# Reordering the phases of the FFN up-projection's seven-product block scheme across neighbouring units

A Trainium2 kernel in Tile, reviewed for correctness before it was run.

## The reference

~~~python
import math
import jax, jax.numpy as jnp
from jax import lax
import numpy as np
D_MODEL = 1024
BATCH = 1
SEQ = 1024
DEPTH = 2
MIX_W = D_MODEL
SSD_HEAD_DIM = 64
SSD_INNER = MIX_W // 2
SSD_HEADS = SSD_INNER // SSD_HEAD_DIM
SSD_GROUPS = 2
SSD_HPG = SSD_HEADS // SSD_GROUPS
SSD_STATE = 128
SSD_CONV_K = 4
SSD_CHUNK = 256
SSD_CONV_CH = SSD_INNER + 2 * SSD_GROUPS * SSD_STATE
SSD_PROJ_W = SSD_INNER + SSD_CONV_CH + SSD_HEADS
POOL_W = MIX_W // 4
POOL_WINDOWS = (2, 4, 8, 16)
POOL_GROUPS = len(POOL_WINDOWS)
POOL_CH = POOL_W // POOL_GROUPS
ATT_HEAD_DIM = 64
ATT_W = MIX_W - SSD_INNER - POOL_W
ATT_HEADS = ATT_W // ATT_HEAD_DIM
ATT_PATTERNS = ((128, 1), (512, 4), (2048, 16))
ATT_BLOCK = 128
ROT_DIM = ATT_HEAD_DIM // 4
ROPE_THETA = 500000.0
IN_W = SSD_PROJ_W + POOL_W + 3 * ATT_W
FFN_DIM = 2816
FFN_CONV_K = 3
NORM_EPS = 1e-6
kernel_name = "hybrid_ssd_pool_dilated_attn_trunk"
F32 = jnp.float32
def rmsnorm(x, g):
    xf = x.astype(F32)
    y = xf * lax.rsqrt(jnp.mean(xf * xf, axis=-1, keepdims=True) + NORM_EPS)
    return (y * g.astype(F32)).astype(x.dtype)
def causal_dwconv(x, w, b):
    k, ch = w.shape
    y = lax.conv_general_dilated(x, w.astype(x.dtype)[:, None, :], window_strides=(1,),
                                 padding=[(k - 1, 0)], dimension_numbers=("NWC", "WIO", "NWC"),
                                 feature_group_count=ch)
    return y + b.astype(x.dtype)
def ssd_chunked(xs, da, bm, cm):
    b, s, g, j, p = xs.shape
    n = bm.shape[-1]
    pad = (-s) % SSD_CHUNK
    sp = s + pad
    nc = sp // SSD_CHUNK
    q = SSD_CHUNK
    xs = jnp.pad(xs, ((0, 0), (0, pad), (0, 0), (0, 0), (0, 0))).reshape(b, nc, q, g, j, p)
    da = jnp.pad(da, ((0, 0), (0, pad), (0, 0), (0, 0))).reshape(b, nc, q, g, j)
    bm = jnp.pad(bm, ((0, 0), (0, pad), (0, 0), (0, 0))).reshape(b, nc, q, g, n)
    cm = jnp.pad(cm, ((0, 0), (0, pad), (0, 0), (0, 0))).reshape(b, nc, q, g, n)
    a_cum = jnp.cumsum(da, axis=2)
    acs = jnp.moveaxis(a_cum, 2, -1)
    seg = acs[..., :, None] - acs[..., None, :]
    causal = jnp.tril(jnp.ones((q, q), dtype=bool))
    lmat = jnp.exp(jnp.where(causal, seg, -jnp.inf))
    cb = jnp.einsum("bclgn,bcsgn->bcgls", cm, bm)
    y_diag = jnp.einsum("bcgjls,bcsgjp->bclgjp", cb[:, :, :, None] * lmat, xs)
    decay_states = jnp.exp(a_cum[:, :, -1:] - a_cum)
    states = jnp.einsum("bclgn,bclgj,bclgjp->bcgjpn", bm, decay_states, xs)
    chunk_decay = jnp.exp(a_cum[:, :, -1])
    def step(h, inp):
        st, dec = inp
        return h * dec[..., None, None] + st, h
    h0 = jnp.zeros((b, g, j, p, n), xs.dtype)
    _, h_in = lax.scan(step, h0, (jnp.moveaxis(states, 1, 0), jnp.moveaxis(chunk_decay, 1, 0)))
    h_in = jnp.moveaxis(h_in, 0, 1)
    y_off = jnp.einsum("bclgn,bcgjpn,bclgj->bclgjp", cm, h_in, jnp.exp(a_cum))
    return (y_diag + y_off).reshape(b, sp, g, j, p)[:, :s]
def ssd_mixer(p_in, conv_w, conv_b, dt_bias, a_log, d_skip, norm_g):
    b, s, _ = p_in.shape
    z = p_in[..., :SSD_INNER].astype(F32)
    xbc = p_in[..., SSD_INNER:SSD_INNER + SSD_CONV_CH]
    dt = p_in[..., SSD_INNER + SSD_CONV_CH:].astype(F32)
    xbc = jax.nn.silu(causal_dwconv(xbc, conv_w, conv_b)).astype(F32)
    xs = xbc[..., :SSD_INNER].reshape(b, s, SSD_GROUPS, SSD_HPG, SSD_HEAD_DIM)
    bm = xbc[..., SSD_INNER:SSD_INNER + SSD_GROUPS * SSD_STATE].reshape(b, s, SSD_GROUPS, SSD_STATE)
    cm = xbc[..., SSD_INNER + SSD_GROUPS * SSD_STATE:].reshape(b, s, SSD_GROUPS, SSD_STATE)
    dt = jax.nn.softplus(dt + dt_bias.astype(F32)).reshape(b, s, SSD_GROUPS, SSD_HPG)
    a = -jnp.exp(a_log.astype(F32)).reshape(SSD_GROUPS, SSD_HPG)
    y = ssd_chunked(xs * dt[..., None], dt * a, bm, cm)
    y = y + d_skip.astype(F32).reshape(SSD_GROUPS, SSD_HPG, 1) * xs
    y = y.reshape(b, s, SSD_GROUPS, SSD_HPG * SSD_HEAD_DIM) * jax.nn.silu(z).reshape(b, s, SSD_GROUPS, -1)
    y = y * lax.rsqrt(jnp.mean(y * y, axis=-1, keepdims=True) + NORM_EPS)
    y = y * norm_g.astype(F32).reshape(SSD_GROUPS, -1)
    return y.reshape(b, s, SSD_INNER)
def pool_mixer(u, pool_w, pool_scale):
    b, s, _ = u.shape
    u = u.astype(F32).reshape(b, s, POOL_GROUPS, POOL_CH)
    cs = jnp.cumsum(u, axis=1)
    outs = []
    for gi, w in enumerate(POOL_WINDOWS):
        cg = cs[:, :, gi]
        lag = jnp.pad(cg, ((0, 0), (w, 0), (0, 0)))[:, :s]
        cnt = jnp.minimum(jnp.arange(1, s + 1), w).astype(F32)[None, :, None]
        outs.append((cg - lag) / cnt)
    pooled = jnp.stack(outs, axis=2)
    y = jnp.einsum("bsgc,gcd->bsgd", pooled - u, pool_w.astype(F32))
    return y.reshape(b, s, POOL_W) * pool_scale.astype(F32)
def partial_rope(t, cos, sin):
    half = ROT_DIM // 2
    t1, t2 = t[..., :half], t[..., half:ROT_DIM]
    c, s = cos[:, :, None], sin[:, :, None]
    return jnp.concatenate([t1 * c - t2 * s, t2 * c + t1 * s, t[..., ROT_DIM:]], axis=-1)
def dilated_branch(q, k, v, window, dilation):
    b, s, h, e = q.shape
    L = s // dilation
    steps = window // dilation
    n_prev = -(-steps // ATT_BLOCK)
    nb = -(-L // ATT_BLOCK)
    lp = nb * ATT_BLOCK
    def strided(t):
        t = t.reshape(b, L, dilation, h, e).transpose(0, 2, 3, 1, 4)
        t = jnp.pad(t, ((0, 0), (0, 0), (0, 0), (0, lp - L), (0, 0)))
        return t.reshape(b, dilation, h, nb, ATT_BLOCK, e)
    def band(t):
        tp = jnp.pad(t, ((0, 0), (0, 0), (0, 0), (n_prev, 0), (0, 0), (0, 0)))
        return jnp.concatenate([tp[:, :, :, j:j + nb] for j in range(n_prev + 1)], axis=4)
    qb, kb, vb = strided(q), strided(k), strided(v)
    kband, vband = band(kb), band(vb)
    sc = jnp.einsum("bdhnqe,bdhnke->bdhnqk", qb, kband) * (e ** -0.5)
    qi = jnp.arange(ATT_BLOCK)[:, None] + n_prev * ATT_BLOCK
    kj = jnp.arange((n_prev + 1) * ATT_BLOCK)[None, :]
    rel = qi - kj
    kpos = jnp.arange(nb)[:, None, None] * ATT_BLOCK + kj[None] - n_prev * ATT_BLOCK
    valid = (rel >= 0) & (rel <= steps) & (kpos >= 0)
    sc = jnp.where(valid, sc, -jnp.inf)
    m = jnp.max(sc, axis=-1, keepdims=True)
    p = jnp.exp(sc - m)
    l = jnp.sum(p, axis=-1)
    o = jnp.einsum("bdhnqk,bdhnke->bdhnqe", p, vband) / l[..., None]
    lse = m[..., 0] + jnp.log(l)
    o = o.reshape(b, dilation, h, lp, e)[:, :, :, :L].transpose(0, 3, 1, 2, 4).reshape(b, s, h, e)
    lse = lse.reshape(b, dilation, h, lp)[..., :L].transpose(0, 3, 1, 2).reshape(b, s, h)
    return o, lse
def dilated_attention(qkv, cos, sin):
    b, s, _ = qkv.shape
    qkv = qkv.astype(F32)
    q = partial_rope(qkv[..., :ATT_W].reshape(b, s, ATT_HEADS, ATT_HEAD_DIM), cos, sin)
    k = partial_rope(qkv[..., ATT_W:2 * ATT_W].reshape(b, s, ATT_HEADS, ATT_HEAD_DIM), cos, sin)
    v = qkv[..., 2 * ATT_W:].reshape(b, s, ATT_HEADS, ATT_HEAD_DIM)
    outs, lses = [], []
    for window, dilation in ATT_PATTERNS:
        o, lse = dilated_branch(q, k, v, window, dilation)
        outs.append(o)
        lses.append(lse)
    wts = jax.nn.softmax(jnp.stack(lses, axis=0), axis=0)
    o = jnp.einsum("rbsh,rbshe->bshe", wts, jnp.stack(outs, axis=0))
    return o.reshape(b, s, ATT_W)
def conv_ffn(h, up, conv_w, conv_b, down):
    hid = causal_dwconv(h @ up, conv_w, conv_b)
    g, u = jnp.split(hid, 2, axis=-1)
    return (jax.nn.silu(g) * u) @ down
def setup_inputs(seed: int = 0) -> dict:
    key = jax.random.key(seed)
    ks = jax.random.split(key, 24)
    nrm = lambda k, shape, scale: jax.random.normal(k, shape, F32) * scale
    dt = jnp.exp(jax.random.uniform(ks[9], (DEPTH, SSD_HEADS), F32) * (math.log(0.1) - math.log(0.001))
                 + math.log(0.001))
    return {
        "x": nrm(ks[0], (BATCH, SEQ, D_MODEL), 1.0),
        "c": nrm(ks[1], (BATCH, D_MODEL), 1.0),
        "positions": (jax.random.randint(ks[2], (BATCH, 1), 0, 1024, jnp.int32)
                      + jnp.arange(SEQ, dtype=jnp.int32)[None, :]),
        "ada_w": nrm(ks[3], (DEPTH, D_MODEL, 6 * D_MODEL), 0.5 * D_MODEL ** -0.5),
        "ada_b": nrm(ks[4], (DEPTH, 6 * D_MODEL), 0.02),
        "norm1_g": 1.0 + nrm(ks[5], (DEPTH, D_MODEL), 0.02),
        "w_in": nrm(ks[6], (DEPTH, D_MODEL, IN_W), D_MODEL ** -0.5),
        "ssd_conv_w": nrm(ks[7], (DEPTH, SSD_CONV_K, SSD_CONV_CH), SSD_CONV_K ** -0.5),
        "ssd_conv_b": nrm(ks[8], (DEPTH, SSD_CONV_CH), 0.02),
        "ssd_dt_bias": dt + jnp.log(-jnp.expm1(-dt)),
        "ssd_a_log": jnp.log(jax.random.uniform(ks[10], (DEPTH, SSD_HEADS), F32, 1.0, 16.0)),
        "ssd_d": 1.0 + nrm(ks[11], (DEPTH, SSD_HEADS), 0.02),
        "ssd_norm_g": 1.0 + nrm(ks[12], (DEPTH, SSD_INNER), 0.02),
        "pool_w": nrm(ks[13], (DEPTH, POOL_GROUPS, POOL_CH, POOL_CH), POOL_CH ** -0.5),
        "pool_scale": 1.0 + nrm(ks[14], (DEPTH, POOL_W), 0.02),
        "w_out": nrm(ks[15], (DEPTH, MIX_W, D_MODEL), MIX_W ** -0.5),
        "norm2_g": 1.0 + nrm(ks[16], (DEPTH, D_MODEL), 0.02),
        "ffn_up": nrm(ks[17], (DEPTH, D_MODEL, 2 * FFN_DIM), D_MODEL ** -0.5),
        "ffn_conv_w": nrm(ks[18], (DEPTH, FFN_CONV_K, 2 * FFN_DIM), FFN_CONV_K ** -0.5),
        "ffn_conv_b": nrm(ks[19], (DEPTH, 2 * FFN_DIM), 0.02),
        "ffn_down": nrm(ks[20], (DEPTH, FFN_DIM, D_MODEL), FFN_DIM ** -0.5),
        "final_g": 1.0 + nrm(ks[21], (D_MODEL,), 0.02),
    }
def reference(x, c, positions, ada_w, ada_b, norm1_g, w_in, ssd_conv_w, ssd_conv_b, ssd_dt_bias,
              ssd_a_log, ssd_d, ssd_norm_g, pool_w, pool_scale, w_out, norm2_g, ffn_up, ffn_conv_w,
              ffn_conv_b, ffn_down, final_g):
    inv_freq = ROPE_THETA ** (-jnp.arange(0, ROT_DIM, 2, dtype=F32) / ROT_DIM)
    ang = positions.astype(F32)[..., None] * inv_freq
    cos, sin = jnp.cos(ang), jnp.sin(ang)
    c_act = jax.nn.silu(c)
    a0 = SSD_PROJ_W
    a1 = SSD_PROJ_W + POOL_W
    for i in range(DEPTH):
        mod = (c_act @ ada_w[i] + ada_b[i])[:, None, :]
        sh1, sc1, g1, sh2, sc2, g2 = jnp.split(mod, 6, axis=-1)
        h = rmsnorm(x, norm1_g[i]) * (1.0 + sc1) + sh1
        proj = h @ w_in[i]
        y_ssd = ssd_mixer(proj[..., :a0], ssd_conv_w[i], ssd_conv_b[i], ssd_dt_bias[i],
                          ssd_a_log[i], ssd_d[i], ssd_norm_g[i])
        y_pool = pool_mixer(proj[..., a0:a1], pool_w[i], pool_scale[i])
        y_att = dilated_attention(proj[..., a1:], cos, sin)
        mix = jnp.concatenate([y_ssd, y_pool, y_att], axis=-1).astype(x.dtype)
        x = x + g2.dtype.type(1) * g1 * (mix @ w_out[i]) if False else x + g1 * (mix @ w_out[i])
        h = rmsnorm(x, norm2_g[i]) * (1.0 + sc2) + sh2
        x = x + g2 * conv_ffn(h, ffn_up[i], ffn_conv_w[i], ffn_conv_b[i], ffn_down[i])
    return rmsnorm(x, final_g)
_drawn_inputs = setup_inputs
def setup_inputs(seed=0):
    import zlib
    import numpy as np
    out = dict(_drawn_inputs(seed))
    spreads = {}
    factors = {'norm1_g': 5.718,
     'ssd_conv_b': 29.745,
     'ssd_d': 64.0,
     'ssd_norm_g': 48.961,
     'pool_scale': 8.0,
     'norm2_g': 6.903,
     'ffn_conv_b': 7.22,
     'final_g': 7.428}
    for name, (base, spread) in spreads.items():
        noise = np.random.default_rng([zlib.crc32(name.encode()), seed]).standard_normal(out[name].shape)
        drawn = base * np.exp(spread * noise) if base else spread * noise
        out[name] = __import__('jax').numpy.asarray(drawn.astype(out[name].dtype))
    for name, factor in factors.items():
        out[name] = (out[name] * factor).astype(out[name].dtype)
    return out
~~~

## The kernel before

This version passed the check below.

Parts that the change does not touch are left out, as marked.

~~~python
import math
from contextlib import ExitStack
import concourse.bass as bass
import concourse.tile as tile
from concourse import mybir
from concourse._compat import with_exitstack
F32 = mybir.dt.float32
F32R = mybir.dt.float32r
I32 = mybir.dt.int32
AF = mybir.ActivationFunctionType
ALU = mybir.AluOpType
PSUM = bass.MemoryType.PSUM
T = 1024
D = 1024
L = 2
EPS = 1e-6
NFF = 22
GROUPS = (4, 4, 4, 4, 2, 4)
ORDER = ("a1 A1 B0 a1 A1 C0 a3 A1 a2 A2 X0 A2 a3 A1 a1 X1 A1 a2 b1 z0 b2 s1 A1 B1 A1 b1 s1 b2 s1 A1 s1 b2 z1 "
         "s1 A1 b1 s3 b4 C1 A2 s1 A1 X3 A1 X2 A3 u0 m1 t1 A2 m1 t1 A1 t1 u1 A1 z2 p0 p1 o t1 z3 t2 x q1 t2 y "
         "q3 n1 v0 q3 n1 q1 v1")
START = "x0 x1 c0 h0 w0 S0 S1 C0 R0 R1 H0 X0 M0 c1 h1 w1 C1 H1 N1"
WP4 = 8 * 132
RING = ("ex",) * 6 + ("pm", "pt") * 2 + ("xd", "bc", "th") * 2
CUTS = ((0, 512, 1024), (0, 512, 1024), (0, 512, 768, 1024))
_COLS = [("n1g", 8), ("n2g", 8), ("adab", 48), ("cw", 32), ("cb", 8), ("sng", 4), ("psc", 2),
         ("dsk", 4), ("dtb", 8), ("alog", 8)]
_OFF = {}
# ... lines 29 to 32 left out
NPAR = _n
CH_B = (4, 8)
CH_C = (5, 9)
CH_XS = (6, 7, 10, 11)
CH_Z = (12, 13, 14, 15)
CH_U = (16, 17)
@with_exitstack
def tile_trunk(ctx, tc, xT_d, c_d, ck_d, adas_d, pos_d, par_d, pff_d, fg_d, adaw_d, win_d, wv_d, poolw_d, wout_d, up_d, down2_d, down_d,
# ... lines 41 to 45 left out
    const = ctx.enter_context(tc.tile_pool(name="const", bufs=1))
    hp = ctx.enter_context(tc.tile_pool(name="hp", bufs=16))
    iop = ctx.enter_context(tc.tile_pool(name="iop", bufs=16))
    p4p = ctx.enter_context(tc.tile_pool(name="p4p", bufs=3))
    p2p = ctx.enter_context(tc.tile_pool(name="p2p", bufs=3))
    rawp = ctx.enter_context(tc.tile_pool(name="rawp", bufs=2))
    whp = ctx.enter_context(tc.tile_pool(name="whp", bufs=4))
    wlp = ctx.enter_context(tc.tile_pool(name="wlp", bufs=4))
    smp = ctx.enter_context(tc.tile_pool(name="smp", bufs=2))
    psA = ctx.enter_context(tc.tile_pool(name="psA", bufs=2, space=PSUM))
    psB = ctx.enter_context(tc.tile_pool(name="psB", bufs=4, space=PSUM))
    drp = ctx.enter_context(tc.tile_pool(name="drp", bufs=1, space=bass.MemoryType.DRAM))
    nosync = mybir.DependencyInfo(mybir.DependencyClass.NoSync, mybir.DependencyReason.DATA)
    def after(ins, dep, info=nosync):
        if dep is not None:
            tc.add_manual_dep(ins.ins, dep.ins.name, info, reason="order of the phases")
        return ins
    def ht(name):
        return hp.tile([128, T], F32R, tag="h", name=name)
    def io(name, dt=F32):
        return iop.tile([128, T], dt, tag="io", name=name)
    def p4(name, dt=F32, n=T):
        return p4p.tile([128, WP4], dt, tag="p4", name=name)[:, 0:n]
    def p2(name, tag, bufs):
        return p2p.tile([128, 512], F32, tag=tag, name=name, bufs=bufs)
    def pa(name):
        return psA.tile([128, T], F32, tag="pa", name=name)
    def pb(name, tag):
        return psB.tile([128, 512], F32, tag=tag, name=name, bufs=2 if tag == "ps" else 1)
    def sm(name, n, tag=None, bufs=None):
        return smp.tile([128, n], F32, tag=tag or name, name=name, bufs=bufs or 1)
    HALF = (slice(0, 512), slice(512, 1024))
    PARTS = [[slice(a, b) for a, b in zip(p, p[1:])] for p in CUTS]
    ident = const.tile([128, 128], F32, name="ident")
    tri = const.tile([128, 128], F32, name="tri")
    ones = const.tile([128, 128], F32, name="ones")
    neg = const.tile([128, 512], F32, name="neg")
    crow = const.tile([128, 40], F32, name="crow")
    fg = const.tile([128, 8], F32, name="fg")
    eps = const.tile([128, 1], F32, name="eps")
    cact = const.tile([128, D], F32, name="cact")
    ccol = const.tile([128, 8], F32, name="ccol")
    par = [const.tile([128, NPAR], F32, name=f"par{l}") for l in range(L)]
    mod = [const.tile([128, 48], F32, name=f"mod{l}") for l in range(L)]
    mod2 = const.tile([128, 8], F32, name="mod2")
    acol = [const.tile([128, 16], F32, name=f"acol{l}") for l in range(L)]
# ... lines 92 to 103 left out
    def ada_col(l, j, take=None):
        for i in range(2):
            r = take("araw") if take else rawp.tile([128, 528], F32, tag="raw", name="araw")[:, 0:512]
# ... lines 107 to 120 left out
    def wcast(raw, n):
        hi = whp.tile([128, 528], F32R, tag="wh", name="whi")
        lo = wlp.tile([128, 528], F32R, tag="wl", name="wlo")
# ... lines 124 to 138 left out
    def square_add(acc, t, first, eng=dve):
        if first:
            return act.activation(acc, t, AF.Square)
        sq = p2("sq", "nh", 3)[:, 0:acc.shape[-1]]
        r = act.activation(sq, t, AF.Square)
        eng.tensor_tensor(acc, acc, sq, op=ALU.add)
        return r
    def rstd(acc, n, tab):
        w = acc.shape[-1]
        ps = pb("ssps", "pt")[:, 0:w]
        mm(ps, ones, acc, start=True, stop=True)
        rs = p2("rs", "nr", 2)[:, 0:w]
        rstd_from(ps, n, rs, acc, tab)
        return rs
    def rstd_begin(acc, n, tag, tab):
        nb = acc.shape[-1] // 128
        ps = pa("ssps")[:, 0:512] if tag == "pa" else pb("ssps", tag)
        for b in range(nb):
            mm(ps[:, b:b + 1], acc[:, b * 128:(b + 1) * 128], ones[:, 0:1], start=True, stop=True)
        r, t = sm("rcol", 4, bufs=2), sm("rtmp", 4, bufs=2)
        rstd_from(ps[:, 0:nb], n, r[:, 0:nb], t[:, 0:nb], tab)
        return ps, r, nb
    def rstd_spread(ps, r, nb):
        for b in range(nb):
            spread_last[0] = mm(ps[:, b * 128:(b + 1) * 128], r[:, b:b + 1].to_broadcast([128, 128]), ident, start=True, stop=True)
        return ps[:, 0:nb * 128]
    spread_last = [None]
    def modulate(l, which, k, hs, rs, hi, lo):
        t = p2("ht", "nh", 3)[:, 0:rs.shape[-1]]
        dve.scalar_tensor_tensor(t, x[k][:, hs], acol[l][:, which * 8 + k:which * 8 + k + 1], rs, ALU.mult, ALU.mult)
        j = (24 if which else 0) + k
# ... lines 170 to 175 left out
    def gemm(ps, w, hi, lo, s, kk):
        n = len(w)
        for i in range(n):
            (wh, wl), k = w[i], kk[i]
            mm(ps, wh, hi[k][:, s], start=i == 0, stop=False)
            mm(ps, wh, lo[k][:, s], start=False, stop=False)
            mm(ps, wl, hi[k][:, s], start=False, stop=i == n - 1)
    def cols(hi, lo, n):
        return [(hi[:, k * 128:(k + 1) * 128], lo[:, k * 128:(k + 1) * 128]) for k in range(n)]
    def chunk_w(src):
        return [w for hi, lo in wload(src, 512) for w in cols(hi, lo, 4)]
    def proj_half(w, ps, hi, lo, hf):
        gemm(ps[:, HALF[hf]], w, hi, lo, HALF[hf], range(8))
    def proj(src, hi, lo, name, begun=None):
        if begun:
            w, ps = begun
        else:
            w, ps = chunk_w(src), pa(name)
# ... lines 194 to 196 left out
    def wspare(raw, p4s):
# ... lines 198 to 200 left out
        else:
            hi, lo = [p2p.tile([128, 512], F32R, tag="th", name="wkeep", bufs=2)[:] for _ in range(2)]
# ... lines 203 to 205 left out
    def wraw(src, n):
        raw = rawp.tile([128, 528], F32, tag="raw", name="wraw")
# ... lines 208 to 213 left out
    def start(t):
        nonlocal last, xtab
        i, n = t[0], int(t[1])
        ks = range(n * 4, n * 4 + 4)
# ... lines 218 to 229 left out
        elif i == "c":
            if n == 1:
                scr[n] = [p2("sraw", t, m) for t, m in (("nh", 3),) * 3 + (("pm", 2),) * 2 + (("pt", 2),) * 2 + (("th", 2),)]
            else:
                scr[n] = [r[:, s] for r in [io("sraw") for _ in ks] for s in HALF]
# ... lines 235 to 247 left out
        elif i == "C":
            row = pb("scrow", "ps")
            for j in range(8):
                mm(row[0:1], ccol[:, j:j + 1], scr[n][j], start=j == 0, stop=j == 7)
            rsb = p2("scr", "th", 2)
            act.copy(rsb[0:1], row[0:1])
            col = pb("sccol", "po")
            for j in range(4):
                mm(col[:, j:j + 1], rsb[0:1, j * 128:(j + 1) * 128], ones[0:1, 0:1], start=True, stop=True)
            act.copy(mod[0][:, 8 + n * 4:12 + n * 4], col[:, 0:4])
            ada_fin(0, 1, n * 4, 4)
        elif i == "R":
            if n == 0:
                rss.extend(rstd_begin(acc[:, HALF[hf]], D, ("pt", "pa")[hf], xtab) for hf in range(2))
            else:
                for hf in range(2):
# ... lines 264 to 267 left out
        elif i == "M":
            for k in ks:
                t = p4("xt")
                act.activation(t, x[k], AF.Identity, scale=acol[0][:, k:k + 1], bias=mod[0][:, k:k + 1])
                act.copy(hh[0][k], t)
                last = dve.tensor_tensor(hh[1][k], t, hh[0][k].bitcast(F32), op=ALU.subtract)
        else:
            for k in ks:
# ... lines 276 to 278 left out
                act.activation(hh[0][k], t, AF.Identity, bias=shc)
                last = dve.scalar_tensor_tensor(hh[1][k], t, shc, hh[0][k].bitcast(F32), ALU.add, ALU.subtract)
    last = xtab = None
    for t in START.split():
        start(t)
    nc.scalar.dma_start(crow, crow_d)
    posi = smp.tile([128, 64], I32, tag="dtsp", name="posi", bufs=1)
    nc.scalar.dma_start(posi, pos_d)
    trig_d = drp.tile([2, 8, 2, T], F32, name="trig_d")
    rope_d = drp.tile([128, T], F32, name="rope_d")
# ... lines 289 to 292 left out
    x_d = drp.tile([8, 128, T], F32, name="x_d")
    def rope_table(dep):
        trig = p2("trig", "pt", 2)[:, 0:192].rearrange("p (i t) -> p i t", i=3)
        ang = sm("ang", 64, tag="u1")
        kk_ = sm("angk", 64, tag="u2")
        rr = sm("angr", 64, tag="rc")
        after(dve.tensor_copy(ang, posi), last)
        dve.tensor_scalar(ang, ang, crow[:, 0:1], None, op0=ALU.mult)
        MAGIC = 1.5 * 2.0 ** 23
# ... lines 302 to 309 left out
        PI_ = 3.1415925
# ... lines 311 to 322 left out
    def vproj(st, blocks, tags):
        tiles = []
        for t in tags:
# ... lines 326 to 328 left out
            else:
                tiles.append(pb("vps", t)[:, 0:264])
        hi, lo = st["h"]
        for k in range(8):
            wh, wl = st["w"][k // 2]
            o = (k % 2) * 264
            for ps, b in zip(tiles, blocks):
                hc = hi[k][:, b * 128:(b + 1) * 128]
                lc = lo[k][:, b * 128:(b + 1) * 128]
                mm(ps, hc, wh[:, o:o + 264], start=k == 0, stop=False)
                mm(ps, hc, wl[:, o:o + 264], start=False, stop=False)
                mm(ps, lc, wh[:, o:o + 264], start=False, stop=k == 7)
        for ps, b in zip(tiles, blocks):
            r = act.copy(st["V"][b // 4][:, b % 4, :], ps[:, 0:256])
            dve.tensor_tensor(st["dt"][:, b * 8:b * 8 + 8], ps[:, 256:264], P(st["l"], "dtb", 0, 8), op=ALU.add)
        return r
    def layer(l, hi, lo, end, st):
# ... lines 346 to 355 left out
        def rope(j):
            R = p4("R")
# ... lines 358 to 366 left out
        if l == 0:
            st = mixer_start(l, hi, lo, wv0)
            rope_table(vproj(st, range(8), ("pa", "pa", "ps", "ps", "pt", "po")))
        rt = io("rt")
        if l == 0:
# ... lines 372 to 380 left out
        if l > 0:
            vproj(st, range(4, 8), ("ps", "ps", "pt", "po"))
        Vr, dtt = st["V"], st["dt"]
        rope(0)
# ... lines 385 to 387 left out
        VX = io("VX")
        vx = VX[:].rearrange("p (r n) -> p r n", r=4)
        v_d = drp.tile([T, 256], F32, name=f"v_d{l}")
# ... lines 391 to 395 left out
        def vdiag(j):
            VY = io("VY")
# ... lines 398 to 423 left out
        dve.scalar_tensor_tensor(da[:].rearrange("p (b h) -> p b h", h=8), dtsp[:].rearrange("p (b h) -> p b h", h=8),
                                 -1.0, na[:].unsqueeze(1).to_broadcast([128, 8, 8]), ALU.mult, ALU.mult)
        aps = pb("acsps", "pt")
        mm(aps[:, 0:64], tri, da, start=True, stop=True)
        mm(aps[:, 64:128], ones, da, start=True, stop=True)
        acs = sm("acs", 64)
        dve.tensor_copy(acs, aps[:, 0:64])
# ... lines 431 to 436 left out
        acs_d = drp.tile([8, 2, 512], F32, name=f"acs_d{l}")
        for hf in range(2):
            tp = pb("acsTp", "pt")
            for c in range(4):
                nc.tensor.transpose(tp[0:8, c * 128:c * 128 + 128], acs3[:, hf * 4 + c, :], ident)
            at = p2("acsT", "th", 2)
            act.copy(at[0:8], tp[0:8])
            nc.gpsimd.dma_start(acs_d[hf * 4:hf * 4 + 4].rearrange("c g (h t) -> (g h) c t", h=4),
# ... lines 445 to 472 left out
        def attention(j):
            qq, kk, ql = stack(j)
            vy = vdiag(j)
            OF, OT, OL = p4("OF", n=WP4), p4("OT", n=WP4), p4("OL", n=WP4)
# ... lines 477 to 482 left out
            for r in range(4):
                S = pb("S", "ps")
                P = p2("P", "pm", 2)
                spans = []
                for t, (o, n) in enumerate(((0, 64), (128, 192))):
                    for hh in range(2):
                        a = o + n * hh
                        mm(S[:, a:a + n], qc[hh][:, t, r, :], kc[hh][:, r, 0:n], start=True, stop=False)
                        mm(S[:, a:a + n], lc[hh][:, t, r, :], kc[hh][:, r, 0:n], start=False, stop=True)
                        spans.append((a, a + n, 256 + 64 * t, of[:, r, t, 128 + hh:129 + hh], of[:, r, t, 130 + hh:131 + hh]))
                softmax(S, spans, of[:, r, :, 128:130], P)
                tp = pb("PTp", "pt")
                for c, b in enumerate((0, 256, 128, 384)):
                    nc.tensor.transpose(tp[:, c * 128:c * 128 + 128], P[:, b:b + 128], ident)
                PT = p2("PT", "pt", 2)
                act.copy(PT, tp)
                O = pb("O", "po")
                mm(O[:, 0:128], PT[:, 0:128], vy[:, 0, r, :], start=True, stop=True)
                mm(O[:, 128:256], PT[:, 128:256], vy[:, 1, r, :], start=True, stop=False)
                for hh in range(2):
                    c = (2 * j + hh) * 64
                    mm(O[:, 128 + 64 * hh:192 + 64 * hh], PT[:, 256 + 128 * hh:384 + 128 * hh], vx[:, r, c:c + 64],
                       start=False, stop=hh == 1)
                act.copy(of[:, r, :, 0:128], O[:, 0:256].rearrange("p (t c) -> p t c", t=2))
                yield
            o_d = drp.tile([T, 132], F32, name=f"o_d{l}{j}")
# ... lines 509 to 511 left out
            for i in range(8):
                k0, n = max(i - 1, 0) * 128, min(i + 1, 2) * 128
                qs = slice(i * 128, i * 128 + 128)
                S = pb("S", "ps")
                P = p2("P", "pm", 2)
                spans = []
                for hh in range(2):
                    a = n * hh
                    mm(S[:, a:a + n], qq[hh][:, qs], kk[hh][:, k0:k0 + n], start=True, stop=False)
                    mm(S[:, a:a + n], ql[hh][:, qs], kk[hh][:, k0:k0 + n], start=False, stop=True)
                    spans.append((a, a + n, 256 - n, ol[:, i, 128 + hh:129 + hh], ol[:, i, 130 + hh:131 + hh]))
                softmax(S, spans, ol[:, i, 128:130], P)
                tp = pb("PTp", "pt")
                for c in range(2 * n // 128):
                    nc.tensor.transpose(tp[:, c * 128:c * 128 + 128], P[:, c * 128:c * 128 + 128], ident)
                PT = p2("PT", "pt", 2)
                act.copy(PT[:, 0:2 * n], tp[:, 0:2 * n])
                O = pb("O", "po")
# ... lines 530 to 538 left out
            M = sm("M", 16).rearrange("p (b h) -> p b h", h=2)
            W = sm("W", 32).rearrange("p (i b h) -> p i b h", i=2, h=2)
            Z = sm("Z", 32).rearrange("p (i b h) -> p i b h", i=2, h=2)
# ... lines 542 to 555 left out
            for hf in range(2):
                bs = slice(4 * hf, 4 * hf + 4)
                dve.tensor_tensor(ol[:, bs, 0:128], ol[:, bs, 0:128], ot[:, bs, 0:128], op=ALU.add)
                tp = pb("oTp", "pt")
                for b in range(4):
                    nc.tensor.transpose(tp[:, b * 128:(b + 1) * 128], ol[:, 4 * hf + b, 0:128], ident)
                act.copy(oT[j][:, HALF[hf]], tp)
        def convsilu(ch, cc, name):
# ... lines 564 to 569 left out
            for hf in range(2):
                th = p2("th", "th", 2)
                act.activation(th, acc[:, HALF[hf]], AF.Tanh)
                dve.scalar_tensor_tensor(acc[:, HALF[hf]], th, 1.0, acc[:, HALF[hf]], ALU.add, ALU.mult)
            return acc
        def zsilu(j):
            ps = proj(win_d[l, CH_Z[j]], hi, lo, f"z{j}")
            z = io(f"z{j}")
            for hf in range(2):
                hs = HALF[hf]
                th = p2("th", "th", 2)
                act.activation(th, ps[:, hs], AF.Tanh, scale=0.5)
                dve.scalar_tensor_tensor(z[:, hs], th, 1.0, ps[:, hs], ALU.add, ALU.mult)
            return z
        def ssd_chunk(g, c, Bt, Ct, xs, H):
            cs = slice(c * 128, (c + 1) * 128)
            h4 = slice(g * 4, g * 4 + 4)
            pr = pb("pr", "ps")
            mm(pr[:, 0:128], Bt[:, cs], Ct[:, cs], start=True, stop=True)
            nc.tensor.transpose(pr[:, 128:256], Bt[:, cs], ident)
            for j in range(2):
                nc.tensor.transpose(pr[:, 256 + j * 128:384 + j * 128], xs[j][:, cs], ident)
            cb = smp.tile([128, 256], F32, tag="cb", name="cb", bufs=2)
            dve.tensor_tensor(cb[:, 0:128], pr[:, 0:128], tri, op=ALU.mult)
            act.copy(cb[:, 128:256], pr[:, 128:256])
            xd = smp.tile([128, 2, 4, 64], F32, tag="xd", name="xd", bufs=2)
            p4h = pr[:, 256:512].rearrange("p (h e) -> p h e", h=4)
            dve.tensor_tensor(xd[:, 0], p4h, dt3[:, c, h4].unsqueeze(2).to_broadcast([128, 4, 64]), op=ALU.mult)
            bc = smp.tile([128, 512], F32, tag="bc", name="bc", bufs=2)
            nc.gpsimd.dma_start(bc, acs_d[c, g:g + 1].to_broadcast([128, 512]))
            bc4 = bc[:].rearrange("p (j h n) -> p j h n", j=2, h=2)
            E = p2("E", "nr", 2)
            E3 = E[:, 0:256].rearrange("p (j n) -> p j n", j=2)
            Lm = p2("Lm", "nh", 3)
            L3 = Lm[:].rearrange("p (h n) -> p h n", h=4)
            for h in range(4):
# ... lines 606 to 614 left out
            if c < 7:
                dve.tensor_tensor(xd[:, 1], xd[:, 0], ds3[:, c, h4].unsqueeze(2).to_broadcast([128, 4, 64]), op=ALU.mult)
                st = pb("st", "pt")
                mm(st[:, 0:256], cb[:, 128:256], xd[:, 1].rearrange("p h e -> p (h e)"), start=True, stop=True)
                Hn = smp.tile([128, 256], F32, tag="H", name=f"H{g}", bufs=2)
                if c == 0:
                    act.copy(Hn, st[:, 0:256])
                else:
# ... lines 623 to 625 left out
                    dve.tensor_tensor(Hn, Hn, st[:, 0:256], op=ALU.add)
            Yp = pb("Yp", "po")
            for h in range(4):
                p0 = 64 * (h % 2)
                mm(Yp[p0:p0 + 64, (h // 2) * 128:(h // 2) * 128 + 128], xd[:, 0, h, :],
                             Lm[:, h * 128:(h + 1) * 128], start=True, stop=True)
            if c > 0:
                for j in range(2):
                    mm(Yp[:, 256 + j * 128:384 + j * 128], H[:, j * 128:(j + 1) * 128], Ct[:, cs], start=True, stop=True)
            yo = Yp[:, 0:256]
            if c > 0:
# ... lines 637 to 643 left out
        def ssd_norm(g):
            Y = xs[2 * g:2 * g + 2]
            for j in range(2):
                dve.scalar_tensor_tensor(Y[j], Y[j], 0.5, z[g * 2 + j], ALU.mult, ALU.mult)
            for hf in range(2):
                hs = HALF[hf]
                acc = p2("acc", "nr", 2)[:]
                for j in range(2):
                    sq = square_add(acc, Y[j][:, hs], j == 0)
# ... lines 653 to 666 left out
        def pool(cc, u):
# ... lines 668 to 690 left out
            h_, l_ = ht("plh"), ht("pll")
            pw = p2("pw", "th", 2)[:, 0:128]
            nc.scalar.dma_start(pw, poolw_d[l, cc])
            for hf in range(2):
                pp_ = pb("plp", "pt")
                mm(pp_, pw, pd[:, HALF[hf]], start=True, stop=True)
                sc = P(l, "psc", cc)
                act.activation(h_[:, HALF[hf]], pp_, AF.Identity, scale=sc)
# ... lines 699 to 703 left out
        def ssd(g):
            H = None
            for c in range(8):
                H = ssd_chunk(g, c, Bt[g], Ct[g], xs[2 * g:2 * g + 2], H)
# ... lines 708 to 752 left out
    def ffn(l, ys, end):
        nonlocal x
        xf_d = drp.tile([8, 128, T], F32, name=f"xf_d{l}")
        act_d = [drp.tile([128, T], F32, name=f"act_d{l}_{f}") for f in range(NFF)]
        H0, H1 = HALF
        dsh = sm("dsh", 4)
        dve.tensor_tensor(dsh, mod[l][:, 28:32], mod[l][:, 24:28], op=ALU.subtract)
        acol2 = lambda k: acol[l][:, 8 + k:9 + k]
        sh2 = lambda k: mod[l][:, 24 + k:25 + k]
        ops = {n: [None] * 4 for n in ("B11", "B21", "B22", "T1", "T2", "T3", "T4")}
        ring = [0]
        def wr(name, dt=F32):
            ring[0] += 1
            t = RING[(ring[0] - 1) % len(RING)]
            return (smp if t in ("xd", "bc") else p2p).tile([128, 512], dt, tag=t, name=name, bufs=RING.count(t))[:]
        def both(t):
            return t[:, H0], t[:, H1]
        def store(k, hs):
            nc.scalar.dma_start(xf_d[k, :, hs], x[k][:, hs])
        def first_half(k, hs, rs):
            t = x[k][:, hs]
            dve.scalar_tensor_tensor(t, t, acol2(k), rs, ALU.mult, ALU.mult)
            n = "B11" if k < 4 else "B21"
            h_, l_ = ops[n][k % 4] = both(ht(n))
            act.activation(h_, t, AF.Identity, bias=sh2(k))
            dve.scalar_tensor_tensor(l_, t, sh2(k), h_.bitcast(F32), ALU.add, ALU.subtract)
        def hl(h_, l_, raw):
            act.copy(h_, raw)
            dve.tensor_tensor(l_, raw, h_.bitcast(F32), op=ALU.subtract)
        def others(rs):
            for k in range(8):
                t = x[k][:, H1]
                dve.scalar_tensor_tensor(t, t, acol2(k), rs, ALU.mult, ALU.mult)
                if k < 4:
                    nc.gpsimd.tensor_tensor(x[k][:, H0], t, x[k][:, H0], op=ALU.subtract)
            t2 = [r[:, h] for r in (p4("T2"), p4("T2")) for h in HALF]
            for j in range(4):
                dve.scalar_tensor_tensor(t2[j], x[j + 4][:, H1], sh2(j + 4), x[j][:, H0], ALU.add, ALU.subtract)
                h24, l24 = ht("T24h"), ht("T24l")
                ops["T2"][j], ops["T4"][j] = zip(both(h24), both(l24))
                hl(*ops["T2"][j], t2[j])
            yield "T2"
            for j in range(4):
                h13, l13 = io("T13h", F32R), io("T13l", F32R)
                ops["T1"][j], ops["T3"][j] = zip(both(h13), both(l13))
                hl(*ops["T1"][j], x[j][:, H0])
            yield "T1"
            for j in range(4):
                t12 = x[j][:, H1]
                dve.scalar_tensor_tensor(t12, x[j + 4][:, H1], dsh[:, j:j + 1], t12, ALU.add, ALU.subtract)
                hl(*ops["T3"][j], t12)
            yield "T3"
            for j in range(4):
                t21 = x[j + 4][:, H0]
                dve.scalar_tensor_tensor(t21, t21, sh2(j + 4), t2[j], ALU.add, ALU.subtract)
                hl(*ops["T4"][j], t21)
            yield "T4"
            for j in range(4):
                t22 = x[j + 4][:, H1]
                h_, l_ = ops["B22"][j] = both(io("B22", F32R))
                act.activation(h_, t22, AF.Identity, bias=sh2(j + 4))
                dve.scalar_tensor_tensor(l_, t22, sh2(j + 4), h_.bitcast(F32), ALU.add, ALU.subtract)
            yield "B22"
        steps, made = [], {"B11", "B21"}
        def second_half(hs, rs):
            steps.append(others(rs))
        def product(ps, raw, name, first, dep=None, w=None):
            while name not in made:
                made.add(next(steps[0]))
            wh, wl = w or wcast(raw, 512)
            for k in range(4):
                c = slice(k * 128, k * 128 + 128)
                h_, l_ = ops[name][k]
                after(mm(ps, wh[:, c], h_, start=first and k == 0, stop=False, skip_group_check=not first), dep)
                mm(ps, wh[:, c], l_, start=False, stop=False, skip_group_check=not first)
                mm(ps, wl[:, c], h_, start=False, stop=k == 3, skip_group_check=not first)
        pas = []
        def chain(f):
            if f % 2 == 0:
                pas.append(pa("px"))
            return pas[-1][:, HALF[f % 2]]
        units = {}
        class Unit:
            pass
        def up_w(name, c, i):
            t = wr(name)
            nc.sync.dma_start(t, up_d[l, c, :, HALF[i]])
            return t
        FIRST = ((0, 0), (0, 1), (1, 0), (1, 1), (2, 0), (3, 0), (2, 1))
        def begin():
            for i, (f, second) in enumerate(FIRST):
                raw, w = wraw(up_d[l, f, :, HALF[second]], 512), None
                if i > 3:
                    w = wr("wkeep", F32R), wr("wkeep", F32R)
                    hl(*w, raw)
                if not second:
                    units.setdefault(f, Unit()).X = chain(f)
                    product(units[f].X, raw, "B11", True, spread_last[0] if i == 3 else None, w)
                else:
                    units[f].V1 = pb("pv", ("ps", "ps", "po")[f])
                    product(units[f].V1, raw, "B21", True, spread_last[0] if i == 3 else None, w)
        def prepare(f):
            u = units.setdefault(f, Unit())
            begun = any(g == f for g, _ in FIRST)
            op = nc.gpsimd.tensor_tensor
            u.A11, u.S3, u.A22 = up_w("A11", f, 0), up_w("A21", NFF + f, 0), up_w("A22", NFF + f, 1)
            u.S1 = wr("S1")
            u.S2 = u.A11 if begun else wr("S2")
            op(u.S1, u.S3, u.A22, op=ALU.add)
            op(u.S3, u.A11, u.S3, op=ALU.subtract)
            op(u.S2, u.S1, u.A11, op=ALU.subtract)
            u.A12 = up_w("A12", f, 1)
            u.S4 = u.A12 if (f, 1) in FIRST else wr("S4")
            op(u.S4, u.A12, u.S2, op=ALU.subtract)
        def evict(t, ps):
            with tc.high_priority():
                act.copy(t, ps)
            return t
        def add(t, ps, s):
            with tc.high_priority():
                dve.tensor_tensor(t, ps, s, op=ALU.add)
        def unit(f):
            if f:
                p = units[f - 1]
            if f < NFF:
                if f > 1:
                    prepare(f)
                u = units[f]
                begun = hasattr(u, "X")
                if not begun:
                    u.X = chain(f)
                    product(u.X, u.A11, "B11", True)
                s1 = evict(p2("s1", "nh", 3), u.X)
            if f:
                product(p.X, p.A22, "T4", False)
                evict(p.U[:, H0], p.X)
            if f < NFF:
                product(u.X, u.S2, "T2", False)
                u.U2 = evict(p2("U2", "nr", 2), u.X)
            last = f == NFF - 1
            if last:
                u.V1 = pb("pv", ("ps", "po")[f % 2])
                product(u.V1, u.A12, "B21", True)
            if f:
                product(p.V, p.S4, "B22", False)
                add(p.G[:, H1], p.V, p.U2)
            if f > 1:
                finish(f - 2)
            if f == NFF:
                return
            u.V = pb("pv", ("pt", "ps", "ps", "pt")[f] if f < 4 else ("ps", "pt")[f % 2])
            if f == 0:
                product(u.V, u.S1, "T1", True)
            product(u.X, u.S3, "T3", False)
            U3 = evict(p2("U3", "nh", 3), u.X)
            if not hasattr(u, "V1"):
                u.V1 = pb("pv", ("ps", "po")[f % 2])
                product(u.V1, u.A12, "B21", True)
            u.G, u.U = io("G"), io("U")
            add(u.G[:, H0], u.V1, s1)
            if f:
                product(u.V, u.S1, "T1", True)
            add(u.U[:, H1], u.V, U3)
        def conv(t, cc, name):
            acc = p4(name)
            act.activation(acc, t, AF.Identity, bias=pff[:, 132 + cc:133 + cc], scale=pff[:, 88 + cc:89 + cc])
            for s in (1, 2):
                dve.scalar_tensor_tensor(acc[:, s:T], t[:, 0:T - s], pff[:, (2 - s) * 44 + cc:(2 - s) * 44 + cc + 1],
                                         acc[:, s:T], ALU.mult, ALU.add)
            return acc
        pff = sm("pff", 176)
        nc.scalar.dma_start(pff, pff_d[l])
        prepare(0)
        prepare(1)
        accum_last(wout_d[l, 1], ys, 16, l, None, PARTS[0], first_half, begin, second_half, store)
        todo = [(0, 40 + k) for k in range(8)] + [(1, p * 8 + k) for p in (1, 0, 2, 4, 3, 5) for k in range(8)] if l == 0 else []
        def ada(n, take=None):
            for _ in range(n):
                if todo:
                    ada_col(*todo.pop(0), take)
        def acts(fs, pool):
            out = []
            for f in fs:
                h_, l_ = pool("ah"), pool("al")
                for hs in HALF:
                    raw = wr("raw")
                    nc.sync.dma_start(raw, act_d[f][:, hs])
                    act.copy(h_[:, hs], raw)
                    dve.tensor_tensor(l_[:, hs], raw, h_[:, hs].bitcast(F32), op=ALU.subtract)
                out.append((h_, l_))
            return out
        si = None
        def finish(f):
            nonlocal si
            p = units.pop(f)
            g = conv(p.G, f, "fg")
            u = conv(p.U, NFF + f, "fu")
            si = act.activation(g, g, AF.Silu)
            dve.tensor_tensor(g, g, u, op=ALU.mult)
            nc.sync.dma_start(act_d[f], g)
        for f in range(NFF + 1):
            if f == NFF:
                m0 = acts(range(GROUPS[0]), ht)
            unit(f)
            if f > 6 and f % 2:
                ada(1)
        finish(NFF - 1)
        x = []
        for k in range(8):
            x.append(io(f"xd{l}_{k}"))
            nc.scalar.dma_start(x[k], xf_d[k])
        f0 = 0
        for g, n in enumerate(GROUPS):
            fs = range(f0, f0 + n)
            f0 += n
            if g == len(GROUPS) - 1:
                accum_last(down_d[l, g - 1], acts(fs, lambda m: io(m, F32R)), 40, l, si, *end)
            else:
                m = acts(fs, ht) if g else m0
                for i, _ in enumerate(accum_group(down_d[l, g] if n == 4 else down2_d[l], m, 40, l)):
                    ada(1 + (n > 2 and i % 2), wr)
    cnt_ = [0]
    def accum(ps, n, hs, gcol, l):
        dve.scalar_tensor_tensor(x[n][:, hs], ps, mod[l][:, gcol + n:gcol + n + 1], x[n][:, hs],
                                 ALU.mult, ALU.add)
    def acc_ps():
        cnt_[0] += 1
        return pb("dn", ("ps", "ps", "po")[cnt_[0] % 3])
    def wquad(src, n, kept, m=4):
        raw = wraw(src[n], m * 128)
        return wspare(raw, n < 7) if kept and n > 3 else cols(*wcast(raw, m * 128), m)
    def accum_group(src, m, gcol, l):
        mh, ml = zip(*m)
        for n in range(8):
            w = wquad(src, n, False, len(m))
            ps = pa("dq")
            for hs in HALF:
                gemm(ps[:, hs], w, mh, ml, hs, range(len(m)))
            dve.scalar_tensor_tensor(x[n], ps, mod[l][:, gcol + n:gcol + n + 1], x[n], ALU.mult, ALU.add)
            yield
    def accum_last(src, m, gcol, l, dep, parts, then, early, rest=None, store=None):
        mh, ml = zip(*m)
        tab = table(dep)
        w, done = [], None
        for hs in parts:
            acc = p2("acc", "nr", 2)[:, 0:hs.stop - hs.start]
            for n in range(8):
                if not done:
                    w.append(wquad(src, n, True))
                elif early:
                    then(n, *done)
                ps = acc_ps()[:, 0:hs.stop - hs.start]
                gemm(ps, w[n], mh, ml, hs, range(4))
                accum(ps, n, hs, gcol, l)
                if store:
                    store(n, hs)
                square_add(acc, x[n][:, hs], n == 0, nc.gpsimd if rest and n < 7 else dve)
                if done and not early:
                    then(n, *done)
            done = hs, rstd_spread(*rstd_begin(acc, D, "pt", tab))
        if early:
            early()
        if rest:
            rest(*done)
        else:
            for n in range(8):
                then(n, *done)
    def final(k, hs, rs):
        t = x[k][:, hs]
        dve.scalar_tensor_tensor(t, t, fg[:, k:k + 1], rs, ALU.mult, ALU.mult)
        nc.sync.dma_start(out_d[k, :, hs], t)
    st = {}
    for l in range(L):
        if l + 1 < L:
            nxt, nst = [], {}
            def mod1(k, hs, rs):
                if not nxt:
                    nxt.extend(htiles("h1"))
                modulate(l + 1, 0, k, hs, rs, *nxt)
            def first_mixer():
                n = l + 1
                nst.update(mixer_start(n, *nxt, vweights(n)))
                vproj(nst, range(4), ("pa", "pa"))
# ... lines 1036 to 1045 left out
_OUT = "out_dram"
# ... lines 1047 to 1071 left out
def layout(i):
# ... lines 1073 to 1080 left out
    o["pos"] = con(np.tile(a["positions"].reshape(16, 64), (8, 1)))
# ... lines 1082 to 1123 left out
def kernel(**inputs):
    import concourse.bacc as _bacc
    from concourse.bass_utils import run_bass_kernel_spmd as _run
    nc = _bacc.Bacc("TRN2", target_bir_lowering=False, num_devices=1, dynamic_dma_scratch_size=4096)
    arrays, args = {}, []
    for name, v in layout(inputs).items():
        arrays[f"in_{name}"] = v
        args.append(nc.dram_tensor(f"in_{name}", v.shape, mybir.dt.from_np(v.dtype), kind="ExternalInput").ap())
    args.append(nc.dram_tensor(_OUT, (8, 128, T), F32, kind="ExternalOutput").ap())
# ... lines 1133 to 1138 left out
~~~

## The change

The body of `unit(f)` is split into small phase functions (`p1`, `p6`, `p7`, `p4_`, `p2_`, `p5`, `p5_end`, `p3`), so that the seven products of each column chunk can be ordered freely. Units 0 and 1 get their own opening: the products on operands that are ready first run for both units, and those on the later combinations T3, T4 and B22 come afterwards. TensorE then has work while VectorE and ScalarE are still making the remaining operands. From unit 2 on, the interleaving with the preceding unit stays nearly as it was.

~~~diff
--- before.py
+++ after.py
@@ -870,50 +870,75 @@
             return t
         def add(t, ps, s):
             with tc.high_priority():
                 dve.tensor_tensor(t, ps, s, op=ALU.add)
-        def unit(f):
-            if f:
-                p = units[f - 1]
-            if f < NFF:
-                if f > 1:
-                    prepare(f)
-                u = units[f]
-                begun = hasattr(u, "X")
-                if not begun:
-                    u.X = chain(f)
-                    product(u.X, u.A11, "B11", True)
-                s1 = evict(p2("s1", "nh", 3), u.X)
-            if f:
-                product(p.X, p.A22, "T4", False)
-                evict(p.U[:, H0], p.X)
-            if f < NFF:
-                product(u.X, u.S2, "T2", False)
-                u.U2 = evict(p2("U2", "nr", 2), u.X)
-            last = f == NFF - 1
-            if last:
-                u.V1 = pb("pv", ("ps", "po")[f % 2])
-                product(u.V1, u.A12, "B21", True)
-            if f:
-                product(p.V, p.S4, "B22", False)
-                add(p.G[:, H1], p.V, p.U2)
-            if f > 1:
-                finish(f - 2)
-            if f == NFF:
-                return
-            u.V = pb("pv", ("pt", "ps", "ps", "pt")[f] if f < 4 else ("ps", "pt")[f % 2])
-            if f == 0:
-                product(u.V, u.S1, "T1", True)
+        def p1(f):
+            u = units[f]
+            if not hasattr(u, "X"):
+                u.X = chain(f)
+                product(u.X, u.A11, "B11", True)
+            u.s1 = evict(p2("s1", "nh", 3), u.X)
+        def p6(f):
+            u = units[f]
+            product(u.X, u.S2, "T2", False)
+            u.U2 = evict(p2("U2", "nr", 2), u.X)
+        def p7(f):
+            u = units[f]
             product(u.X, u.S3, "T3", False)
-            U3 = evict(p2("U3", "nh", 3), u.X)
+            u.U3 = evict(p2("U3", "nh", 3), u.X)
+        def p4_(f):
+            u = units[f]
+            product(u.X, u.A22, "T4", False)
+            evict(u.U[:, H0], u.X)
+        def p2_(f):
+            u = units[f]
             if not hasattr(u, "V1"):
                 u.V1 = pb("pv", ("ps", "po")[f % 2])
                 product(u.V1, u.A12, "B21", True)
+        def p5(f):
+            u = units[f]
             u.G, u.U = io("G"), io("U")
-            add(u.G[:, H0], u.V1, s1)
-            if f:
-                product(u.V, u.S1, "T1", True)
-            add(u.U[:, H1], u.V, U3)
+            add(u.G[:, H0], u.V1, u.s1)
+            u.V = pb("pv", ("pt", "ps", "ps", "pt")[f] if f < 4 else ("ps", "pt")[f % 2])
+            product(u.V, u.S1, "T1", True)
+        def p5_end(f):
+            u = units[f]
+            add(u.U[:, H1], u.V, u.U3)
+        def p3(f):
+            u = units[f]
+            product(u.V, u.S4, "B22", False)
+            add(u.G[:, H1], u.V, u.U2)
+        def unit(f):
+            if f == 0:
+                for g in (0, 1):
+                    p1(g)
+                    p6(g)
+                p5(0)
+                p7(0)
+                p5_end(0)
+                return
+            if f == 1:
+                p7(1)
+                p4_(0)
+                p5(1)
+                p5_end(1)
+                p3(0)
+                return
+            if f < NFF:
+                prepare(f)
+                p1(f)
+            p4_(f - 1)
+            if f < NFF:
+                p6(f)
+            if f == NFF - 1:
+                p2_(f)
+            p3(f - 1)
+            finish(f - 2)
+            if f < NFF:
+                p7(f)
+                p2_(f)
+                p5(f)
+                p5_end(f)
         def conv(t, cc, name):
             acc = p4(name)
             act.activation(acc, t, AF.Identity, bias=pff[:, 132 + cc:133 + cc], scale=pff[:, 88 + cc:89 + cc])
             for s in (1, 2):
~~~

## The check

The check is the build for the chip, then a run in the instruction-level simulator with its race detector on. The run must end, and the outputs must be finite and agree with the reference within bounds. The ways it can end:

A. it passes
B. a data race: two accesses to the same memory (SBUF, PSUM or DRAM) that nothing orders, a PSUM bank conflict among them
C. a semaphore race: a wait that different increments can meet, or an increment or clear that is not ordered with a wait and can change what the wait sees
D. deadlock or hang: instructions wait on each other for ever, whether the build finds the cycle, the simulator stops, or the run times out
E. NaN or inf turns up in an output or on the way
F. wrong values: finite, but they differ from the reference by more than the check allows
G. a read of memory that was never written or still holds another tile's data, or an access out of bounds
H. the build refuses the kernel: no space, an operand or instruction that the hardware rules do not allow, or a check of the builder such as low-precision accumulation
I. the chip stops the program with an error

## The review, before the run

**Arithmetic.** Each `X` still accumulates B11, T2, T3, T4, with evictions to `s1`, `U2`, `U3` and `U[:, H0]` in that order. Each `V` starts with T1, is read into `U[:, H1]`, takes B22 and is read into `G[:, H1]`. The sums are unchanged. `others` yields T2, T1, T3, T4, B22, and the new first uses come in that order.

**PSUM.** An `X` is one 512-column half of a `pa` tile, one bank by the Trainium skill's "PSUM — Partial Sum Buffer". `chain(4)` needs the tile of X0 and X1, which `p4_(0)` and `p4_(1)` finish in units 1 and 2. The two `ps` slots first hold V1 of units 0 and 1. `p5(0)` and `p5(1)` read those before `u.V` of unit 1 or 2 is written. `pt` goes to V of unit 0, then unit 3. `po` goes to V1 of unit 2, then unit 3. Safe.

**Small tiles.** Tag `nr` has two slots, for `U2` of units 0 and 1. The first is free after `p3(0)`, before `p6(2)`. Tag `nh` has three: s1 of 0, s1 of 1 and U3 of 0, and `p5(0)` releases the first before U3 of 1. Safe.

**Weight ring.** It has 16 slots: `prepare(0)` and `prepare(1)` take ten and `begin` takes six. `prepare(2)` reuses unit 0's tiles, whose last reader is `p3(0)` in unit 1. Safe.

**`h` tiles.** B11 and B21 take 8 and T24h/T24l take 8, together 16. Unchanged.

**`io` tiles.** This tag has `bufs=16` and deserves the least trust. The eight `x` tiles are on it. Their loading is partly left out, but `xd` is plainly `io`, and neither `hp` nor the small pools have room for them. T13h/T13l take 8, B22 takes 4, and each live unit takes a G and a U.

Old order of first writes:
- T13 (8) beside x (8) makes 16. Making T3 ends the use of x[0..3], leaving 12.
- G0 and U0 make 14.
- B22[0] and B22[1] make 16. Each B22[j] is the last reader of x[j+4], so x[4] and x[5] leave for B22[2] and B22[3].
- x[6] and x[7] leave for G1 and U1. The peak is exactly 16.

New order:
- `p5(0)` writes G0 before T1 is made. With x (8) and G0, only seven T13 tiles fit at once. The eighth waits for x[0], which making T3[0] releases. That work needs no new `io` tile and can go ahead, so this point survives.
- After T3: T13 8, x[4..7] 4, G0 and U0, together 14.
- `unit(1)` runs `p5(1)` and `p5_end(1)` before `p3(0)`. G1 and U1 are first written there, making 16.
- `p3(0)` then asks for B22, and `both(io("B22", F32R))` needs a seventeenth slot.

Who could release one?
- x[4..7] are read by the B22 step itself (`t22 = x[j + 4][:, H1]`), so x[4] cannot go before B22[0] is written.
- The T13 tiles serve T1 and T3 of every later unit.
- G0 and U0 are released by `finish(0)`, after `add(u.G[:, H1], u.V, u.U2)`, which follows the B22 product.
- G1 and U1 wait for `p3(1)`, which also needs B22.

Every holder waits for B22, and B22 waits for a holder. First writes of one tag follow code order, so B22 cannot overtake G1 and U1; `tc.high_priority()` in `add` favours G1 and U1 too. The build should report the deadlock. Moving `p3(0)` ahead of `p5(1)` would restore the old count.

**Other risks.** Semaphores come from Tile. The last unit is handled: `p2_(21)` runs early and is guarded by `hasattr`, and `finish(20)` and `finish(21)` both run. No shapes or dtypes changed.

Chances: A 6%, B 1%, C 1%, D 87%, E 1%, F 1%, G 1%, H 2%, I 0%.

Forecast: D

## The result

The version deadlocked.

~~~text
DeadlockException: Deadlock detected!
Tile pff_13347 (needed by I-13348, InstDMACopy from kernel.py::949) is waiting for a slot of tag 'pff' (without tag= or offset=, a tile's tag is its name) of pool 'smp' (bufs=1); all of that tag's slots are held by pff_3913.
Tile B22_4677 (needed by I-4678, InstActivation from kernel.py::813) is waiting for a slot of tag 'io' of pool 'iop' (bufs=16); all of that tag's slots are held by G_4542, G_4656, T13h_4546, T13h_4550, T13h_4554, T13h_4558, T13l_4547, T13l_4551, T13l_4555, T13l_4559, U_4543, U_4657, xx0_4_3494, xx0_5_3496, xx0_6_3498, xx0_7_3500.
Tile A12_5122 (needed by I-5123, InstDMACopy from kernel.py::839) is waiting for a slot of tag 'pt' of pool 'p2p' (bufs=2); all of that tag's slots are held by A12_4833, A22_4827.
Tile A21_5265 (needed by I-5266, InstDMACopy from kernel.py::839) is waiting for a slot of tag 'xd' of pool 'smp' (bufs=2); all of that tag's slots are held by A22_4962, S4_4835.
Tile U2_4754 (needed by I-4755, InstTensorCopy from kernel.py::869) is waiting for a slot of tag 'nr' of pool 'p2p' (bufs=2); all of that tag's slots are held by U2_4520, U2_4540.
Tile A22_5267 (needed by I-5268, InstDMACopy from kernel.py::839) is waiting for a slot of tag 'bc' of pool 'smp' (bufs=2); all of that tag's slots are held by A11_4958, S1_4964.
Tile whi_4856 (needed by I-4858, InstTensorCopy from kernel.py::124) is waiting for a slot of tag 'wh' of pool 'whp' (bufs=4); all of that tag's slots are held by whi_4689, whi_4756, whi_4784, whi_4839.
Tile A22_5115 (needed by I-5116, InstDMACopy from kernel.py::839) is waiting for a slot of tag 'ex' of pool 'p2p' (bufs=6); all of that tag's slots are held by A11_4823, A11_5111, A12_4716, A12_4969, A21_5113, S4_4971.
Tile wraw_7947 (needed by I-7948, InstDMACopy from kernel.py::208) is waiting for a slot of tag 'raw' of pool 'rawp' (bufs=2); all of that tag's slots are held by wraw_7865, wraw_7903.
If the tiles on a line above must be live at the same time, raise bufs= for their tag or give some of them another tag.
  line 1158, in kernel: with tile.TileContext(nc) as tc:
~~~

## The repair

A later version passed the same check. Against the failing version:

~~~diff
--- before.py
+++ after.py
@@ -796,35 +796,39 @@
                 h13, l13 = io("T13h", F32R), io("T13l", F32R)
                 ops["T1"][j], ops["T3"][j] = zip(both(h13), both(l13))
                 hl(*ops["T1"][j], x[j][:, H0])
             yield "T1"
             for j in range(4):
                 t12 = x[j][:, H1]
                 dve.scalar_tensor_tensor(t12, x[j + 4][:, H1], dsh[:, j:j + 1], t12, ALU.add, ALU.subtract)
                 hl(*ops["T3"][j], t12)
             yield "T3"
+            b22 = [io("B22", F32R) for _ in range(4)]
             for j in range(4):
                 t21 = x[j + 4][:, H0]
                 dve.scalar_tensor_tensor(t21, t21, sh2(j + 4), t2[j], ALU.add, ALU.subtract)
                 hl(*ops["T4"][j], t21)
             yield "T4"
             for j in range(4):
                 t22 = x[j + 4][:, H1]
-                h_, l_ = ops["B22"][j] = both(io("B22", F32R))
-                act.activation(h_, t22, AF.Identity, bias=sh2(j + 4))
+                h_, l_ = ops["B22"][j] = both(b22[j])
+                b22_last[0] = act.activation(h_, t22, AF.Identity, bias=sh2(j + 4))
                 dve.scalar_tensor_tensor(l_, t22, sh2(j + 4), h_.bitcast(F32), ALU.add, ALU.subtract)
             yield "B22"
+        b22_last = [None]
         steps, made = [], {"B11", "B21"}
         def second_half(hs, rs):
             steps.append(others(rs))
-        def product(ps, raw, name, first, dep=None, w=None):
+        def ready(name):
             while name not in made:
                 made.add(next(steps[0]))
+        def product(ps, raw, name, first, dep=None, w=None):
+            ready(name)
             wh, wl = w or wcast(raw, 512)
             for k in range(4):
                 c = slice(k * 128, k * 128 + 128)
                 h_, l_ = ops[name][k]
                 after(mm(ps, wh[:, c], h_, start=first and k == 0, stop=False, skip_group_check=not first), dep)
                 mm(ps, wh[:, c], l_, start=False, stop=False, skip_group_check=not first)
                 mm(ps, wl[:, c], h_, start=False, stop=k == 3, skip_group_check=not first)
         pas = []
         def chain(f):
@@ -862,21 +866,21 @@
             op(u.S3, u.A11, u.S3, op=ALU.subtract)
             op(u.S2, u.S1, u.A11, op=ALU.subtract)
             u.A12 = up_w("A12", f, 1)
             u.S4 = u.A12 if (f, 1) in FIRST else wr("S4")
             op(u.S4, u.A12, u.S2, op=ALU.subtract)
         def evict(t, ps):
             with tc.high_priority():
                 act.copy(t, ps)
             return t
-        def add(t, ps, s):
+        def add(t, ps, s, dep=None):
             with tc.high_priority():
-                dve.tensor_tensor(t, ps, s, op=ALU.add)
+                after(dve.tensor_tensor(t, ps, s, op=ALU.add), dep)
         def p1(f):
             u = units[f]
             if not hasattr(u, "X"):
                 u.X = chain(f)
                 product(u.X, u.A11, "B11", True)
             u.s1 = evict(p2("s1", "nh", 3), u.X)
         def p6(f):
             u = units[f]
             product(u.X, u.S2, "T2", False)
@@ -890,25 +894,27 @@
             product(u.X, u.A22, "T4", False)
             evict(u.U[:, H0], u.X)
         def p2_(f):
             u = units[f]
             if not hasattr(u, "V1"):
                 u.V1 = pb("pv", ("ps", "po")[f % 2])
                 product(u.V1, u.A12, "B21", True)
         def p5(f):
             u = units[f]
-            u.G, u.U = io("G"), io("U")
-            add(u.G[:, H0], u.V1, u.s1)
             u.V = pb("pv", ("pt", "ps", "ps", "pt")[f] if f < 4 else ("ps", "pt")[f % 2])
             product(u.V, u.S1, "T1", True)
+            if f == 1:
+                ready("B22")
+            u.G, u.U = io("G"), io("U")
+            add(u.G[:, H0], u.V1, u.s1, b22_last[0] if f == 1 else None)
         def p5_end(f):
             u = units[f]
-            add(u.U[:, H1], u.V, u.U3)
+            add(u.U[:, H1], u.V, u.U3, b22_last[0] if f == 1 else None)
         def p3(f):
             u = units[f]
             product(u.V, u.S4, "B22", False)
             add(u.G[:, H1], u.V, u.U2)
         def unit(f):
             if f == 0:
                 for g in (0, 1):
                     p1(g)
                     p6(g)
~~~

## Which parts matter

Each of these was run through the same check:

- only the part of the repair at lines 805 to 805 (from `for j in range(4):`) of the failing version: deadlocked, as before
- only the part of the repair at lines 819 to 822 (from `def product(ps, raw, name, first, dep=None, w=None):`) of the failing version: deadlocked, as before
- only the part of the repair at lines 871 to 873 (from `def add(t, ps, s):`) of the failing version: deadlocked, as before
- the repair without its part at lines 899 to 905 (from `u.G, u.U = io("G"), io("U")`) of the failing version: deadlocked, as before

## Why

The fault is the order of calls in `unit(1)`: `p5(1)` and `p5_end(1)` stand before `p3(0)`. `p5(1)` first writes G of unit 1 and `p5_end(1)` first writes U of unit 1. `p3(0)` is the first product on `"B22"`. Only there does the generator `others` reach its last step, `h_, l_ = ops["B22"][j] = both(io("B22", F32R))`. All these tiles share tag `io` with `bufs=16`.

Count of `io` slots in the order of first writes:
- Eight x tiles stand there at the start. `p5(0)` adds G of unit 0, then makes the eight T13 tiles.
- Making T3 ends the use of x[0..3]. `p5_end(0)` writes U of unit 0. That leaves 8 T13, x[4..7], one G and one U, which is 14.
- `p5(1)` and `p5_end(1)` add G and U of unit 1, which makes 16.
- `p3(0)` asks for the first B22, the seventeenth tile.

The message lists exactly these holders: two G, two U, eight T13 and `xx0_4_3494` to `xx0_7_3500`. No B22 is among them, so `B22_4677` is the tile of j = 0. All sixteen holders come earlier in code order than this waiter.

None of them can leave. x[4] is read by the step that writes B22[0]. The T13 tiles serve T1 and T3 of later units. G and U of unit 0 end in `finish(0)`, after `p3(0)`. G and U of unit 1 end after `p3(1)`, which also reads B22. The old order ran the B22 product before the second G and U. Each B22 then took a free slot or one that an x tile had just left.

The remaining lines of the message fit tiles queued behind this one. In code order the two held U2 tiles come first and `U2_4754` later. The add in `p3` reads a U2 last, and that add follows the B22 product. `pff_13347` likewise comes long after `pff_3913`, which the unfinished FFN still holds.

The part of the repair at lines 899 to 905 is needed: the repair without it deadlocked as before. It calls `ready("B22")` for f == 1 before G and U of unit 1, so the B22 first writes come ahead of theirs. The count then goes from 14 to 16 with two B22. x[4] and x[5] make room for the other two, and x[6] and x[7] for G and U. No `bufs` is raised, so this is a cure by order and not a silenced check.

Splitting `ready` out of `product` and adding `dep` to `add` only give that part its tools. Each of those two alone deadlocked. So did the early list `b22 = [io("B22", F32R) for _ in range(4)]` alone, but there the loop still called `io("B22", F32R)` itself and left the list unused. The repair without lines 899 to 905 did use the list, and its deadlock agrees with a slot being taken at the first write and not at the `tile()` call.

Some things are not settled. The `b22_last[0]` dependency ties the high-priority adds behind the last B22 activation. By the rule that first writes of one tag follow code order it looks redundant, but the repair without it was not run. Also not run are the repair without the early list, the repair without moving the T1 product ahead of G and U, and the plain swap of `p3(0)` before `p5(1)`. The T1 move is not what the message is about, since all eight T13 tiles had their slots.

## On a chip

No program reaches the chip: the build stops on leaving the `TileContext`, as the message shows. The shortage is still real and not a whim of the checker, since the code needs seventeen live tiles in sixteen slots. If such waits were emitted they could never be met, which the Trainium skill's "Debugging Trainium Hangs" names as a cause of hangs; no run above shows that.

## The review in hindsight

The review was right in both letter and cause. The deciding step was to count tag `io` by first write in the new order. It found 14 after T3, 16 after `p5(1)` and `p5_end(1)`, and then "`both(io("B22", F32R))` needs a seventeenth slot". It then asked of every holder what would release it and found each one behind B22. The tool's list of sixteen holders is the same list.

The other suspicion on this tag, G of unit 0 written before the T13 tiles, was rightly closed. The message shows all eight T13 tiles in place and x[0..3] gone. The separate checks of the `nr` tag and the weight ring also hold as counts. Those tags do appear in the message, but for tiles further down the code. The proposed move of `p3(0)` ahead of `p5(1)` was not run; the actual repair likewise puts the first writes of B22 ahead of G and U of unit 1, by calling `ready("B22")` early. There is no real flaw to name.

## What to carry to other kernels

When phases of a pipelined loop are reordered, recount every shared tag in the new order of first writes, including tiles that a generator makes only when a product first asks for them. At the peak, ask of each holder which instruction releases it and whether that instruction stands behind the waiter. Calling `tile()` earlier was not enough here; the repair needed its part that puts the freeing work ahead of the new tiles.
